# A change to a kernel

A Trainium2 kernel in raw Bass. Each change is traced through the code before it is run; then its result is given, and at the end why.

## The inputs

From the reference program:

~~~python
D_MODEL = 1024
BATCH = 1
SEQ = 256
DEPTH = 2
CHUNK = 64
NORM_EPS = 1e-6
ROPE_BASE = 10000.0
RET_HEADS = 4
RET_DK = 128
RET_DV = 128
RET_QK_W = RET_HEADS * RET_DK
RET_W = RET_HEADS * RET_DV
RET_GN_EPS = 1e-5
RWKV_HEAD = 64
RWKV_HEADS = 8
RWKV_W = RWKV_HEADS * RWKV_HEAD
RWKV_DECAY_LORA = 64
RWKV_AAA_LORA = 64
RWKV_GATE_LORA = 160
RWKV_GN_EPS = 64e-5
RWKV_SPLITS = (RWKV_W, 2 * RWKV_W, 3 * RWKV_W, 3 * RWKV_W + RWKV_DECAY_LORA, 3 * RWKV_W + RWKV_DECAY_LORA + RWKV_AAA_LORA)
RWKV_COLS = 3 * RWKV_W + RWKV_DECAY_LORA + RWKV_AAA_LORA + RWKV_GATE_LORA
MLA_HEADS = 8
MLA_Q_LORA = 256
MLA_KV_LORA = 128
MLA_NOPE = 64
MLA_ROPE = 32
MLA_V = 64
MLA_W = MLA_HEADS * MLA_V
Q_BLOCK = 128
N_BRANCH = 3
BRANCH_W = 512
IN_SIZES = (RET_QK_W, RET_QK_W, RET_W, RET_W, RWKV_COLS, MLA_Q_LORA, MLA_KV_LORA + MLA_ROPE, N_BRANCH * D_MODEL)
IN_SPLITS = tuple(np.cumsum(IN_SIZES)[:-1].tolist())
IN_COLS = sum(IN_SIZES)
D_FF = 2816
N_EXPERTS = 8
TOP_K = 2
~~~

The reference program's inputs, by name, type and shape:

~~~text
x: float32 [1, 256, 1024]
positions: int32 [1, 256]
attn_norm: float32 [2, 1024]
w_in: float32 [2, 1024, 7360]
rwkv_mu: float32 [2, 1824]
rwkv_w0: float32 [2, 512]
rwkv_w2: float32 [2, 64, 512]
rwkv_a0: float32 [2, 512]
rwkv_a2: float32 [2, 64, 512]
rwkv_g2: float32 [2, 160, 512]
rwkv_k_k: float32 [2, 512]
rwkv_k_a: float32 [2, 512]
rwkv_r_k: float32 [2, 8, 64]
rwkv_lnx_w: float32 [2, 512]
mla_q_norm: float32 [2, 256]
mla_w_qb: float32 [2, 256, 768]
mla_kv_norm: float32 [2, 128]
mla_w_kvb: float32 [2, 128, 1024]
w_branch: float32 [2, 3, 512, 1024]
w_o: float32 [2, 1024, 1024]
ffn_norm: float32 [2, 1024]
ffn_w_gate: float32 [1, 1024, 2816]
ffn_w_up: float32 [1, 1024, 2816]
ffn_w_down: float32 [1, 2816, 1024]
moe_router: float32 [1, 1024, 8]
moe_w_gate: float32 [1, 8, 1024, 3584]
moe_w_up: float32 [1, 8, 1024, 3584]
moe_w_down: float32 [1, 8, 3584, 1024]
final_norm: float32 [1024]
~~~

## The kernel

This version passes the check below. Parts that the changes do not touch are left out, as marked.

~~~python
import numpy as np
import concourse.bass as bass
from concourse import mybir
F32 = mybir.dt.float32
I32 = mybir.dt.int32
ALU = mybir.AluOpType
ACT = mybir.ActivationFunctionType
AX = mybir.AxisListType
P = 128
SEQ, D, DEPTH, CHUNK = 256, 1024, 2, 64
T = SEQ // P
KD = D // P
RH, RW = 4, 512
NH, HD, W = 8, 64, 512
LORA = 288
RWCOLS = 3 * W + LORA
NOPE, ROPE, QK = 64, 32, 96
# ... lines 18 to 21 left out
RING = 3
# ... lines 23 to 25 left out
HALF = SLOT // 2
# ... lines 27 to 36 left out
    at, width = packed_four(i // 4)
# ... lines 38 to 43 left out
def constants():
# ... lines 45 to 52 left out
    sc, tc = s % CHUNK, np.arange(CHUNK)[None, :]
# ... lines 54 to 56 left out
    lv = []
# ... lines 58 to 116 left out
IN_PANELS = [(C_RWKV + 1536, LORA), (C_RWKV, 512), (C_RWKV + 512, 512), (C_RWKV + 1024, 512),
             (0, 512), (512, 512), (1024, 512), (1536, 512), (C_MLA, MLAC)]
FFN_COLS = [512] * 5 + [256]
PAIRED = [4 * e + hp for hp in range(4) for e in range(2)]
def layer_jobs(l):
    A, V = "act", "vec"
# ... lines 123 to 129 left out
    out += [(f"mq{t}{u}", A) for t in range(T) for u in range(2)]
    out += [(f"oR{t}", A) for t in range(T)]
# ... lines 132 to 146 stand in the diff
        for lv in range(LEVELS):
            out += [(f"T{t}{lv}{g}", V) for g in range(2)]
# ... lines 149 to 155 stand in the diff
        else:
            out += [("S3", V), ("dU30", V), ("dU31", V), ("br211", V)]
# ... lines 158 to 171 left out
JOBS = layer_jobs(0) + layer_jobs(1)
JOB_AT = {n: i for i, (n, _) in enumerate(JOBS)}
def place_jobs():
    bank_of, before, last = {}, {}, {b: -1 for b in range(BANKS)}
# ... lines 176 to 185 left out
BANK_OF, BEFORE = place_jobs()
PANELS = panels()
# ... lines 188 to 231 left out
class Own:
# ... lines 233 to 235 left out
    def step(self, ins, sem=None):
        sem = sem or self.step_sem
        self.count[id(sem)] = self.count.get(id(sem), 0) + 1
        ins.then_inc(sem, 1)
        self.last = (sem, self.count[id(sem)])
    def free(self, ins, job):
        self.step(ins, self.freed_sem)
        assert JOBS[JOB_AT[job]][1] == self.name
        assert self.count[id(self.freed_sem)] == freed_count(JOB_AT[job], self.name), job
    def settle(self):
        self.eng.wait_ge(*self.last)
class Signals:
    def __init__(self, nc):
        new = nc.alloc_semaphore
# ... lines 250 to 259 left out
        self.i_hi_ready = new("i_hi_ready")
        self.i_lo_ready = new("i_lo_ready")
        self.i_half_used = new("i_half_used")
        self.i_x_hi_ready = new("i_x_hi_ready")
        self.i_x_lo_ready = new("i_x_lo_ready")
# ... lines 265 to 283 left out
        self.product_ready = new("product_ready")
# ... lines 285 to 287 left out
        self.vec_step = new("vec_step")
# ... lines 289 to 306 left out
        self.scan_in_ready = new("scan_in_ready")
# ... lines 308 to 311 left out
        self.ret_done = new("ret_done")
        self.qa_sumsq = new("qa_sumsq")
        self.qa_ready = new("qa_ready")
        self.mla_query_ready = new("mla_query_ready")
# ... lines 316 to 321 stand in the diff
        self.state_ready = new("state_ready")
        self.rwkv_done = new("rwkv_done")
# ... lines 324 to 355 left out
def build(nc, x, positions, all_gains, w_in, rwkv_mu, rwkv_w0, rwkv_w2, rwkv_a0, rwkv_a2, rwkv_g2, rwkv_k_k,
# ... lines 357 to 359 left out
    def sb(name, shape, dt=F32, where=None):
        size = -(-int(np.prod(shape[1:])) * 4 // 32) * 32
        if where is None:
            where = at[0]
            at[0] += size
        return nc.alloc_sbuf_tensor_at(name, shape, dt, offset=where)
# ... lines 366 to 371 left out
    stat = sb("stat", [P, 8, 16])
    den = sb("den", [P, NH, T])
    smax_at = at[0]
    smax = sb("smax", [P, NH, T])
# ... lines 376 to 383 left out
    hnT_at = at[0]
    hnT = sb("hnT", [P, KD, SEQ])
# ... lines 386 to 392 stand in the diff
    E = at[0] + -(at[0] + VEC_COLS * 4) % even
    at[0] = E
# ... lines 395 to 397 left out
    scratch = at[0]
    prev = sb("prev", [P, T, RWCOLS])
    kk = sb("kk", [P, T, W], where=scratch)
# ... lines 401 to 403 left out
    ec_at = at[0]
    ec = sb("ec", [P, T, W])
    enc = sb("enc", [P, T, W])
    gg = sb("gg", [P, T, W])
    y_rwkv = sb("y_rwkv", [P, T, W], where=hn_at)
    qa = sb("qa", [P, T, MLAC])
    B = at[0]
# ... lines 411 to 414 left out
    ix_hi = sb("ix_hi", [P, KD, SEQ], F32R, where=ec_at - 4096)
    ix_lo = sb("ix_lo", [P, KD, SEQ], F32R, where=ec_at + 4096)
    i_hi = sb("i_hi", [P, 4, HALF], F32R, where=B + 16384)
# ... lines 418 to 422 left out
    mv = sb("mv", [P, T, NH, NOPE], where=B + 43008)
    sm = sb("sm", [P, 2, 384], where=B + 47104)
    pT = sb("pT", [P, 2, 384], where=B + 50176)
# ... lines 426 to 438 left out
    zz = sb("zz", [P, W], where=B + 40960)
    uu = sb("uu", [P, T, W], where=B + 43008)
    nw = sb("nw", [P, 4, P], where=B + 47104)
    st = sb("st", [P, 3, 4, HD], where=B + 49152)
# ... lines 443 to 456 stand in the diff
    g_hi = [sb(f"g_hi{n}", [P, QUARTER], F32R, where=w) for n, w in enumerate(
        (B + 53248, E + 8320, E + 12416, ec_at - 4096, hn_at + 4096))]
    hmT_hi = sb("hmT_hi", [P, 22, SEQ], F32R, where=B)
    hmT_lo = sb("hmT_lo", [P, 22, SEQ], F32R, where=B + 22528)
# ... lines 461 to 484 left out
        where = small[0]
        small[0] += -(-int(np.prod(shape[1:])) * 4 // 32) * 32
        return sb(name, shape, dt, where=where)
# ... lines 488 to 507 left out
    ey_rows = nc.dram_tensor("ey_rows", [EY_ROWS, D], F32, kind="Internal").ap()
# ... lines 509 to 511 left out
    def C(name, a=0, b=None):
        o, n = CONST_AT[name]
        return cst[:, o + a:o + (n if b is None else b)]
# ... lines 515 to 517 left out
    def VEC(name, a=0, b=None):
        o, n = VEC_AT[name]
        return vec[:, o + a:o + (n if b is None else b)]
    def each(ap, n=T):
        return ap.unsqueeze(1).to_broadcast([ap.shape[0], n, ap.shape[1]])
    def wide(ap, n):
        return ap.unsqueeze(len(ap.shape)).to_broadcast(list(ap.shape) + [n])
    psum = nc.alloc_psum_tensor("bank", [P, BANKS * 512], F32)
# ... lines 526 to 530 left out
    slot_loaded = [nc.alloc_semaphore(f"slot{i}_loaded") for i in range(RING)]
# ... lines 532 to 534 left out
    def product(eng, job):
        eng.wait_ge(s.product_ready, JOB_AT[job] + 1)
        return banks[BANK_OF[job]]
    def read_out(eng, job):
        k = JOB_AT[job]
        eng.wait_ge(freed[JOBS[k][1]], freed_count(k, JOBS[k][1]))
    def used_up(n):
        kind, l, j, _ = PANELS[n]
# ... lines 543 to 550 left out
        width = FFN_COLS[q // 4] * 4 if q < 24 else FFN_COLS[(q - 24) // 2] // P * D // 2
        return ring[:, (FIRST_FFN + q // 2) % RING, width * (q % 2):width * (q % 2) + width], width
    NIN = 2 * len(IN_PANELS)
    def in_half(l, q, ring=ring):
        width = IN_PANELS[q // 2][1] * KD // 2
        return ring[:, (PANELS.index(("in", l, q // 2, 1))) % RING, width * (q % 2):width * (q % 2) + width], width
    def in_half_used(eng, l, q):
        if q % 2:
            eng.wait_ge(s.product_ready, JOB_AT[f"in{q // 2}_1.{l}"] + 1)
        else:
            eng.wait_ge(s.i_half_used, NIN // 2 * l + q // 2 + 1)
    def ffn_half_used(eng, q):
        if q < 24 and q % 2:
            eng.wait_ge(s.product_ready, JOB_AT[f"f{'gu'[q // 2 % 2]}{q // 4}1.0"] + 1)
# ... lines 565 to 568 left out
    def g_quarter_used(eng, l, n):
        if n % 4 == 3:
            eng.wait_ge(s.product_ready, JOB_AT[f"gt{n // 4 * 2 + 1}.{l}"] + 1)
# ... lines 572 to 592 left out
        at_, width = glu_bank(j, r), GROUPS[k] * n
# ... lines 594 to 608 left out
    def _(sp):
        sp.dma_start(cst[:, 0:P], const[:, 0:P]).then_inc(s.ident_loaded, 16)
        sp.dma_start(h[:, 0, :], x[0, 0:P, :]).then_inc(x_loaded[0], 16)
        def unit(e, j, u, opening, part=slice(0, 2 * HALF), sem=None):
            i = slot_of(opening, UNITS * j + u)
            src = moe_units[e, u:u + 1].rearrange("o q (p n) -> p (o q n)", p=P)
            sp.dma_start(slots[i][:, part], src[:, part]).then_inc(sem or unit_loaded[i], 16)
        def first_free(u):
            if u == 0:
                sp.wait_ge(s.product_ready, JOB_AT["br111.1"] + 1)
            elif u == 4:
                sp.wait_ge(s.merged_done, 2 * 2 * T)
            elif u == 5:
                read_out(sp, "gT11.1")
            elif u in (6, 7):
                sp.wait_ge(*used_up(NPAN - 8 + u))
            elif u == 8:
                sp.wait_ge(s.product_ready, JOB_AT["router.1"] + 1)
        for n, (kind, l, j, _) in enumerate(PANELS):
            if n == NPAN - 1:
                sp.wait_ge(s.rwkv_done, 2 * T)
                unit(slice(0, 1), 0, 0, True, slice(0, HALF), s.first_half_loaded)
            if n == RING:
                sp.dma_start(cst[:, P:], const[:, P:]).then_inc(s.const_loaded, 16)
            if n >= RING:
                sp.wait_ge(*used_up(n - RING))
            if n == PANELS.index(("gate", 0, 3, 1)):
                sp.dma_start(ey_rows[ALWAYS_STORED:EY_ROWS, :], zeros[:, :]).then_inc(s.ey_stored, 16)
            slot = ring[:, n % RING, :]
            sem = slot_loaded[n % RING]
            def cols(w, c0, width):
                k = w.shape[0] // P
                dst = slot[:, 0:k * width].rearrange("p (c n) -> p c n", c=k)
                sp.dma_start(dst, rows(w)[:, :, c0:c0 + width]).then_inc(sem, 16)
            if n < 2:
                c0, width = IN_PANELS[j]
                for part, loaded in ((slice(0, 4), s.early_loaded[n]), (slice(4, KD), sem)):
                    sp.dma_start(slot[:, part.start * width:part.stop * width].rearrange("p (c n) -> p c n", c=4),
                                 rows(w_in[l])[:, part, c0:c0 + width]).then_inc(loaded, 16)
                    if n == 0 and part.start == 0:
                        sp.dma_start(h[:, 1, :], x[0, P:2 * P, :]).then_inc(x_loaded[1], 16)
# ... lines 650 to 653 left out
            elif kind == "lora":
                sp.dma_start(slot[0:64, 0:512], rwkv_w2[l]).then_inc(sem, 16)
                sp.dma_start(slot[64:128, 0:512], rwkv_a2[l]).then_inc(sem, 16)
                sp.dma_start(slot[:, 512:1024], rwkv_g2[l, 0:128, :]).then_inc(sem, 16)
                for t in range(T):
                    sp.dma_start(slot[32 * t:32 * t + 32, 1024:1536], rwkv_g2[l, 128:160, :]).then_inc(sem, 16)
# ... lines 660 to 665 stand in the diff
                for part, loaded in ((slice(0, 4), s.o_half_loaded), (slice(4, KD), sem)):
                    sp.dma_start(slot[:, part.start * 512:part.stop * 512].rearrange("p (c n) -> p c n", c=4),
                                 rows(w_o[l])[:, part, 512:1024]).then_inc(loaded, 16)
            elif kind == "o":
# ... lines 670 to 676 left out
        for u in range(UNITS):
            if u == SLOTS:
                sp.wait_ge(s.ey_stored, 16)
            if u < SLOTS:
                first_free(u)
            else:
                sp.wait_ge(s.half_done, freed_by(True, u))
            unit(slice(0, 1), 0, u, True, slice(0 if u else HALF, 2 * HALF))
        sp.wait_ge(s.pairs_ready, 1)
        sp.wait_ge(s.items_ready, 1)
        sp_last = sp.value_load(pairs_of[0:1, 0:1], min_val=PAIRS - 1, max_val=ITEMS // 2 - 1)
        def item_units(e, pair, j, opening, stored, last=False):
            for u in range(UNITS):
                sp.wait_ge(s.half_done, pair * (2 * HALVES) + freed_by(opening, UNITS * j + u))
# ... lines 691 to 695 left out
                if u == 7:
                    row, k = stored
                    rows_, groups = CAP[k], GROUPS[k]
                    sp.wait_ge(s.ey_ready, pair * 2 + (j + 1))
                    for p in range(4):
                        dst = ey_rows[bass.ds(row, rows_), 256 * p:256 * p + 256]
# ... lines 702 to 713 left out
        for t in range(T):
            for u in range(2):
                cols = slice(512 * u, 512 * u + 512)
                sp.wait_ge(s.fin_ready, 2 * t + u + 1)
                sp.dma_start(out[0, t * P:(t + 1) * P, cols], fin[:, t, cols]).then_inc(s.out_stored, 16)
        sp.wait_ge(s.out_stored, 16 * 2 * T)
    @block.gpsimd
    def _(pool):
# ... lines 722 to 737 left out
        for l in range(DEPTH):
            if l:
                pool.wait_ge(s.merged_done, 2 * T * l)
            for name, w in (("mu", rwkv_mu[l]), ("w0", rwkv_w0[l]), ("a0", rwkv_a0[l]), ("k_k", rwkv_k_k[l]),
# ... lines 742 to 745 left out
                pool.dma_start(VEC(name), w.partition_broadcast(P)).then_inc(
# ... lines 747 to 774 left out
            for n in range(4, 16):
                g_panel_loaded(pool, l, n)
                if n == 7:
                    pool.wait_ge(s.scan_in_ready, l + 1)
# ... lines 779 to 785 left out
        pool.wait_ge(s.product_ready, JOB_AT["yT11.1"] + 1)
# ... lines 787 to 814 left out
    def _(act):
        own = Own(act, "act", s.act_step, s.freed_act)
        A = nc.scalar
# ... lines 818 to 823 left out
        def copy_out(job, dst, cols=None, rows_=P, scale=1.0):
            b = product(act, job)
            src = b[0:rows_, 0:cols or 512]
            if len(dst.shape) == 3:
                src = src.rearrange("p (a b) -> p a b", a=dst.shape[1])
            own.free(A.activation(dst, src, ACT.Copy, scale=scale), job)
# ... lines 830 to 832 left out
        for l in range(DEPTH):
# ... lines 834 to 850 left out
            for t in range(T):
# ... lines 852 to 854 left out
                for u in range(2):
                    four, tok = slice(4 * u, 4 * u + 4), slice(t * P, (t + 1) * P)
# ... lines 857 to 864 left out
            for j, (c0, width) in enumerate(IN_PANELS):
# ... lines 866 to 870 left out
                for t in range(T):
                    if j < 4:
                        o = 1536 if j == 0 else 512 * (j - 1)
                        dst = pr[:, t, o:o + width]
                    elif j < 8:
                        dst = raw[:, j - 4, t, :]
                    else:
                        dst = qa[:, t, :]
# ... lines 879 to 909 left out
            for t in range(T):
                own.step(A.activation(hn[:, 0, 384 * t:384 * t + 256], qa[:, t, 0:256], ACT.Square,
                                      accum_out=stat[:, 2, 2 * t:2 * t + 1]), s.qa_sumsq)
                own.step(A.activation(hn[:, 0, 384 * t + 256:384 * t + 384], qa[:, t, 256:384], ACT.Square,
                                      accum_out=stat[:, 2, 2 * t + 1:2 * t + 2]), s.qa_sumsq)
# ... lines 915 to 923 stand in the diff
            if l == 0:
                act.wait_ge(s.gain_loaded, 16)
            for t in range(T):
                b = product(act, f"cT{t}.{l}")
# ... lines 928 to 970 left out
            def gate(g):
                n, u, t = BRANCHES[g // 4], g // 2 % 2, g % 2
                b = product(act, f"gt{g}.{l}")
                own.free(A.activation(sigs[n][:, u, t, :], b[:], ACT.Sigmoid, scale=factor(2 * l, t)), f"gt{g}.{l}")
            for u in range(4):
                copy_out(f"mT0{u}.{l}", mqT[0:QK, 2 * u:2 * u + 2, :], rows_=QK)
            for u in range(4):
# ... lines 978 to 995 stand in the diff
            def turned_tile(t):
                b, tok = product(act, f"yT1{t}.{l}"), slice(t * P, (t + 1) * P)
# ... lines 998 to 1019 left out
            for t in range(T):
                for hp in range(4):
                    copy_out(f"kT{t}{hp}.{l}", tT[:, hp, :])
# ... lines 1023 to 1030 stand in the diff
                    copy_out(f"B{t}{u}.{l}", rows_of[:, heads, :], PACKED * (heads.stop - heads.start))
                if t == 0:
# ... lines 1033 to 1043 left out
                copy_out(f"Z{t}.{l}", zz[:])
                for c in range(2):
# ... lines 1046 to 1053 stand in the diff
                for n in range(4 if t else 0):
                    k_high(n)
                for e in range(2):
                    copy_out(f"Y{t}{e}.{l}", y_rwkv[:, t, :].rearrange("p (a b d) -> p a b d", a=4, b=2)[:, :, e, :],
# ... lines 1058 to 1079 left out
            for t in range(T):
# ... lines 1081 to 1087 left out
                for u in range(2 if l == 0 else 0):
                    four, tok = slice(4 * u, 4 * u + 4), slice(t * P, (t + 1) * P)
# ... lines 1090 to 1131 left out
        A.activation(den[:, 0, 0:1], C("ident", 0, 1), ACT.Silu).then_inc(s.ey_ready, 1)
# ... lines 1133 to 1174 left out
    def _(pe):
        M, TR = nc.tensor.matmul, nc.tensor.transpose
        ident = C("ident")
        used = [0]
        def bank(job):
            k = BEFORE[job]
            if k >= 0:
                e = JOBS[k][1]
                pe.wait_ge(freed[e], freed_count(k, e))
            return banks[BANK_OF[job]]
# ... lines 1185 to 1195 left out
        def done(ins):
            ins.then_inc(s.product_ready, 1)
# ... lines 1198 to 1209 left out
        def project(job, lhs, slot, k, width, t, c0=0, row=None):
# ... lines 1211 to 1216 left out
        def three(dst, x, hi, lo, c, t, cols, start, stop):
            tok = slice(t * P, (t + 1) * P)
            for n, (a, v) in enumerate(((x[0], hi), (x[0], lo), (x[1], hi))):
                ins = M(dst, a[:, c, tok], v[:, cols], start=start and n == 0, stop=stop and n == 2,
                        skip_group_check=True)
            return ins
        def keep_on(dst, n):
            for _ in range(n):
                M(dst[:, 0:128], ident, ident, start=True, stop=True)
        pe.wait_ge(s.ident_loaded, 16)
        keep_on(bank("nT00.0"), 5)
        for l in range(DEPTH):
            for t in range(T):
                if l:
# ... lines 1231 to 1237 left out
            for j, (_, width) in enumerate(IN_PANELS):
# ... lines 1239 to 1246 left out
                bs = [bank(f"in{j}_{t}.{l}") for t in range(T)]
                order = [(r, t) for t in range(T) for r in range(2)] if j == 0 else \
                    [(r, t) for r in range(2) for t in range(T)]
                for r, t in order:
                    q = 2 * j + r
                    lo, _ = in_half(l, q, ring_lo)
                    if j == 0:
                        pe.wait_ge(s.i_x_lo_ready, 2 * T * l + 2 * t + r + 1)
                    pe.wait_ge(s.i_lo_ready, NIN * l + q + 1)
                    for c in range(4):
                        ins = three(bs[t][:, 0:width], (ix_hi, ix_lo), i_hi[:, (q + 1) % 4, :], lo, 4 * r + c, t,
                                    slice(width * c, width * c + width), r + c == 0, r == 1 and c == 3)
                    if r:
                        done(ins)
                    elif t == T - 1:
                        ins.then_inc(s.i_half_used, 1)
            slot = panel("lora")
# ... lines 1264 to 1290 left out
            slot = panel("mla")
# ... lines 1292 to 1322 left out
            def gate_units(a, b_):
                for m in range(a, b_):
                    n, r = m // 4, m % 4
                    t, c = (r % 2, r // 2) if n % 4 == 3 else (r // 2, r % 2)
                    if m % 16 == 0:
                        gates[:] = [panel_of("gate", l, m // 16)]
                        for i in range(T):
                            bank(f"gt{n // 2 + i}.{l}")
                    if r == 0:
                        pe.wait_ge(s.g_lo_ready, QUARTERS * l + n + 1)
                    x = 2 * (n % 4) + c
                    dst = banks[BANK_OF[f"gt{n // 4 * 2 + t}.{l}"]]
                    ins = three(dst[:], (gx_hi, gx_lo), g_hi[G_PLACE[n]], g_quarter(l, n, ring_lo), x, t,
                                slice(512 * c, 512 * c + 512), x == 0, x == KD - 1)
                    if x == KD - 1:
                        done(ins)
                    elif r == 3:
                        ins.then_inc(s.g_used, 1)
# ... lines 1341 to 1355 left out
            scan_in = ((kk, 0), (pr, 0), (ab, 0), (pr, 512))
            def turn_mixer_inputs(t):
                for hp in range(4):
                    b = bank(f"kT{t}{hp}.{l}")
# ... lines 1360 to 1412 stand in the diff
                    bank(f"br{n}{u}{t}.{l}")
                dst = banks[BANK_OF[f"br{n}{u}{t}.{l}"]]
                for c in range(a, b_):
                    ins = M(dst[:], yT[n][:, c, t * P:(t + 1) * P], slot[:, D * c + 512 * u:D * c + 512 * u + 512],
                            start=c == 0, stop=c == 3, skip_group_check=True)
                if b_ == 4:
                    done(ins)
            def branch(n, slot, u, t):
# ... lines 1421 to 1427 stand in the diff
                for hp in range(4):
                    read_out(pe, f"kT{t}{hp}.{l}")
                    bs = [bank(f"M{t}{4 * e + hp}.{l}") for e in range(2)]
# ... lines 1431 to 1437 left out
                                if a and c:
                                    done(ins)
# ... lines 1440 to 1445 stand in the diff
                    done(M(bank(f"B{t}{u}.{l}")[:, 0:PACKED * (heads.stop - heads.start)], C("same_block"),
                           rows_of[:, heads, :], start=True, stop=True))
                gate_units(*((50, 64), (72, 80))[t])
# ... lines 1449 to 1495 left out
                bs = [bank(f"W{t}{c}.{l}") for c in range(2)]
# ... lines 1497 to 1514 left out
                def state_sum(n):
                    o = chunks[n % 2]
                    b = bank(f"S{n + 1}.{l}")
                    for hp in range(4):
                        for e in range(2):
                            hh = slice((2 * hp + e) * 64, (2 * hp + e) * 64 + 64)
                            dst = b[64 * e:64 * e + 64, 64 * hp:64 * hp + 64]
# ... lines 1522 to 1525 left out
                if t:
                    pe.wait_ge(s.rwkv_done, T * l + 1)
# ... lines 1528 to 1534 stand in the diff
                for i in range(NH):
                    hh = slice(64 * i, 64 * i + 64)
# ... lines 1537 to 1558 left out
                bs = [bank(f"Y{t}{e}.{l}") for e in range(2)]
                for e, b in enumerate(bs):
                    for hp in range(4):
                        hh = slice((2 * hp + e) * 64, (2 * hp + e) * 64 + 64)
                        for ch in chunks:
                            dst = b[ch, 64 * hp:64 * hp + 64]
                            M(dst, m1[ch, 4 * e + hp, 192:256], vcol[ch, hh], start=hp == 0, stop=False,
                              skip_group_check=True)
                            ins = M(dst, m1[ch, 4 * e + hp, 64:128], uu[ch, t, hh], start=False, stop=hp == 3,
                                    skip_group_check=True)
# ... lines 1569 to 1579 left out
                (last[1] or last[0]).then_inc(s.product_ready, 2)
# ... lines 1581 to 1612 left out
            pe.wait_ge(s.rwkv_done, T * (l + 1))
# ... lines 1614 to 1635 left out
            if l == 0:
# ... lines 1637 to 1646 left out
                for j in range(6):
                    w_ = FFN_COLS[j]
                    for g, jobs in enumerate(("fg", "fu")):
                        used[0] += 1
                        bs = [bank(f"{jobs}{j}{t}.0") for t in range(T)]
# ... lines 1652 to 1713 left out
        read_out(pe, max((n for n in BANK_OF if BANK_OF[n] == 7), key=JOB_AT.get))
# ... lines 1715 to 1858 left out
    def _(dve):
        own = Own(dve, "vec", s.vec_step, s.freed_vec)
        V = nc.vector
        step, settle, free = own.step, own.settle, own.free
        def tt(out_, a, b, op):
            return V.tensor_tensor(out_, a, b, op)
# ... lines 1865 to 1901 left out
        for l in range(DEPTH):
            if l == 0:
                dve.wait_ge(s.gain_loaded, 16)
            def in_lo(q):
                src, width = in_half(l, q)
                dve.wait_ge(s.i_hi_ready, NIN * l + q + 1)
                lo, _ = in_half(l, q, ring_lo)
                step(tt(lo, src, i_hi[:, (q + 1) % 4, 0:width].bitcast(F32), ALU.subtract), s.i_lo_ready)
            def ix_low(t, u):
                four, tok = slice(4 * u, 4 * u + 4), slice(t * P, (t + 1) * P)
                dve.wait_ge(s.i_x_hi_ready, 2 * T * l + 2 * t + u + 1)
# ... lines 1913 to 2009 left out
            def g_low(n):
                if n < 4 or n > 15:
                    dve.wait_ge(s.act_g_hi_ready, 12 * l + (n if n < 4 else n - 12) + 1)
                else:
                    dve.wait_ge(s.pool_g_hi_ready, 12 * l + n - 3)
                step(tt(g_quarter(l, n, ring_lo), g_quarter(l, n), g_hi[G_PLACE[n]][:].bitcast(F32), ALU.subtract),
                     s.g_lo_ready)
# ... lines 2017 to 2041 left out
            dve.wait_ge(s.product_ready, JOB_AT[f"pc.{l}"] + 1)
# ... lines 2043 to 2050 left out
            step(tt(ab[:], ab[:], enc[:], ALU.mult))
            g_low(3)
# ... lines 2053 to 2090 stand in the diff
                gate = sigs[n][:, u, t, :]
                read_out(dve, f"gt{4 * BRANCHES.index(n) + 2 * u + t}.{l}")
                free(tt(gate, b[:], gate, ALU.mult), f"br{n}{u}{t}.{l}")
# ... lines 2094 to 2101 left out
            def turned_low(t):
                tok = slice(t * P, (t + 1) * P)
                lo, hi = yT1_lo[:, :, tok], yT1_hi[:, :, tok].bitcast(F32)
# ... lines 2105 to 2115 left out
                    step(tt(gT_lo[:, part[0], part[1]], gT[:, part[0], part[1]],
                            gT_hi[:, part[0], part[1]].bitcast(F32), ALU.subtract), s.m_lo_ready)
# ... lines 2118 to 2134 stand in the diff
                        wide(stat[:, 5, 8:16], HD), ALU.mult))
                settle()
                step(tt(bonus, bonus, gate_, ALU.mult))
                settle()
                step(tt(gate_, gate_, VEC("lnx"), ALU.mult))
            for t in range(T):
# ... lines 2141 to 2176 left out
                for g in range(2):
                    four = slice(4 * g, 4 * g + 4)
                    step(tt(xt[:, four, :].rearrange("p h (k i) -> p h k i", i=DIAG),
                            xc[:, four, :].unsqueeze(2).to_broadcast([P, 4, CHUNK // DIAG, DIAG]),
                            C("chunk_block").rearrange("p (k i) -> p k i", i=DIAG).unsqueeze(1)
# ... lines 2182 to 2187 stand in the diff
                    for g in range(2):
                        four = slice(4 * g, 4 * g + 4)
# ... lines 2190 to 2195 stand in the diff
                            if name == "X" and lv == LEVELS - 1:
                                continue
                            b = product(dve, f"{name}{t}{lv}{g}.{l}")
# ... lines 2199 to 2258 left out
            def ffn_low(q):
                src, width = ffn_half(q)
                dve.wait_ge(s.f_hi_ready, q + 1)
                lo, _ = ffn_half(q, ring_lo)
# ... lines 2263 to 2267 left out
            def fx_low(t, u):
                four, tok = slice(4 * u, 4 * u + 4), slice(t * P, (t + 1) * P)
# ... lines 2270 to 2367 left out
        def gathered_out(k):
            dve.wait_ge(s.gathered, 2 * k + 2)
            o = CAP[0] * k
            tt(xg[:, 4:KD, o:o + CAP[k]], banks[7].rearrange("p (c n) -> p c n", c=4)[:, :, 0:CAP[k]],
               wide(gains[:, 1, 1, 4:KD], CAP[k]), ALU.mult).then_inc(s.vec_xg_ready, 1)
        def pair_out(pair):
            for u, (c0, n) in enumerate(((3, 3), (6, 2))):
                dve.wait_ge(s.gathered, pair * 3 + (6 + u))
                tt(xg[:, c0:c0 + n, :], banks[1 + u][:, 0:n * SEL].rearrange("p (c n) -> p c n", c=n),
                   wide(gains[:, 1, 1, c0:c0 + n], SEL), ALU.mult).then_inc(s.vec_xg_ready, 1)
        gathered_out(0)
        b = product(dve, "count.1")
        step(stt(out=e8(1), in0=b[:, 0:NE], scalar=8.0, in1=C("order"), op0=ALU.mult, op1=ALU.subtract))
# ... lines 2381 to 2418 left out
        V.tensor_copy(it_f[:, 5:6], C("ident", 0, 1)).then_inc(s.glu_ready, 1)
        V.tensor_copy(it_f[:, 6:7], C("ident", 0, 1)).then_inc(s.eht_ready, 1)
# ... lines 2421 to 2646 left out
~~~

## The check

Each version is built for the chip and then run in the instruction-level simulator with its race detector on. The run must end, and the outputs must be finite and agree with the reference within bounds. A version can fail by a data race, a semaphore race, a deadlock, NaN or inf, wrong values, a read of memory that it has not written, or a refusal by the build. The simulator fills memory that was never written with NaN and refuses most reads of bytes that still belong to an earlier tile.

## Change 1, to the kernel above

~~~diff
--- before.py
+++ after.py
@@ -132,15 +132,15 @@
     out += [(f"mk{t}{u}", A) for t in range(T) for u in range(2)]
     out += [(f"cum{t}", A) for t in range(T)] + [("pc", A)]
     out += [(f"mT{q}{u}", A) for q in range(2) for u in range(4)] + [("gt0", A), ("gt1", A)]
-    for i in range(NH + 2):
-        out += [(f"sM{i}", V)] * (i < NH) + [(f"pT{i - 1}", A)] * (0 < i <= NH)
-        out += [(f"kT0{hp}", A) for hp in range(4)] * (i > NH)
-        out += [(f"oM{i - 2}", V)] * (i > 1)
-        out += [(f"gt{2 + i // 8 * 2 + t}", A) for t in range(T if i == 3 or i > NH else 0)]
+    for i in range(NH + 1):
+        out += [(f"sM{i}", V)] if i < NH else [(f"kT0{hp}", A) for hp in range(4)]
+        out += [(f"gt{2 + i // 8 * 2 + t}", A) for t in range(T if i in (3, NH) else 0)]
+        out += [(f"oP{(i - 3) // 2}", A)] * (i > 2 and i % 2)
+        out += [(f"pT{i - 1}", A)] * (i > 0)
     out += [("yT00", A), ("yT01", A)]
     for t in range(T):
         out += [(f"kT1{hp}", A) for hp in range(4)] * t
-        out += [(f"M{t}{i}", V) for i in PAIRED] + [(f"br0{t}{t}", V)]
+        out += [(f"M{t}{i}", V) for i in PAIRED] + [(f"br0{t}{t}", V)] + [("oP3", A)] * (t == 0)
         out += [(f"B{t}{u}", A) for u in range(len(SPREAD))]
         out += [("gt8", A), ("gt9", A), ("br210", V)] if t else [("gt6", A), ("gt7", A)]
         out += [(f"I{t}{g}", A) for g in range(2)]
@@ -149,7 +149,7 @@
             for g in range(2):
                 out += [(f"X{t}{lv}{g}", V)] * (lv < LEVELS - 1) + [(f"XT{t}{lv}{g}", V)]
         out += [(("br001", "br201")[t], V), (f"Z{t}", A)] + [(f"W{t}{c}", A) for c in range(2)]
-        out += [("yT10", A), ("dU20", V), ("dU21", V)] if t else [("yT20", A), ("yT21", A)]
+        out += [("yT10", A), ("dU20", V), ("dU21", V)] if t else []
         out += [(f"U{t}", A)]
         if t == 0:
             out += [("S1", V), ("br010", V), ("dU10", V), ("dU11", V), ("br200", V), ("S2", V)]
@@ -316,6 +316,7 @@
         self.mla_key_ready = new("mla_key_ready")
         self.masked_ready = new("masked_ready")
         self.prob_ready = new("prob_ready")
+        self.scaled_ready = new("scaled_ready")
         self.merged_done = new("merged_done")
         self.blocks_ready = new("blocks_ready")
         self.x_ready = new("x_ready")
@@ -386,7 +387,6 @@
     hn_at = at[0]
     hn = sb("hn", [P, T, D])
     y_ret = sb("y_ret", [P, T, W], where=hn_at)
-    y_mla = sb("y_mla", [P, T, W], where=hn_at + 4096)
     ring_at = at[0]
     ring = sb("ring", [P, RING, SLOT])
     ring_lo = sb("ring_lo", [P, RING, SLOT], F32R, where=ring_at)
@@ -443,14 +443,14 @@
     merged = sb("merged", [P, T, D], where=B)
     sigs = [sb(f"sig{n}", [P, 2, T, 512], where=w) for n, w in enumerate((E, E + 8192, ec_at))]
     assert VEC_AT["lnx"][0] * 4 >= 16384
-    yT = {n: sb(f"yT{n}", [P, 4, SEQ], where=w) for n, w in ((0, scratch + 4096), (2, ec_at - 4096))}
+    yT = {n: sb(f"yT{n}", [P, 4, SEQ], where=w) for n, w in ((0, scratch + 4096), (2, hn_at + 4096))}
     yT1_hi = sb("yT1_hi", [P, 4, SEQ], F32R, where=scratch)
-    yT1_lo = sb("yT1_lo", [P, 4, SEQ], F32R, where=hn_at + 4096)
+    yT1_lo = sb("yT1_lo", [P, 4, SEQ], F32R, where=ec_at - 4096)
     gT_hi = sb("gT_hi", [P, KD, SEQ], F32R, where=B + 16384)
     gT_lo = sb("gT_lo", [P, KD, SEQ], F32R, where=B + 8192)
     gT = sb("gT", [P, KD, SEQ], where=hnT_at)
     k_hi = [sb(f"k_hi{n}", [P, QUARTER], F32R, where=w) for n, w in enumerate(
-        (B + 24576, B + 28672, B + 32768, B + 36864, B + 40960, scratch + 8192, B + 53248, ec_at - 4096))]
+        (B + 24576, B + 28672, B + 32768, B + 36864, B + 40960, scratch + 8192, B + 53248, hn_at + 4096))]
     k_hi_last = {n: sb(f"k_hi_last{n}", [P, QUARTER], F32R, where=w) for n, w in ((5, B + 45056), (7, B + 49152))}
     gx_hi = sb("gx_hi", [P, KD, SEQ], F32R, where=B + 16384)
     gx_lo = sb("gx_lo", [P, KD, SEQ], F32R, where=hnT_at)
@@ -660,6 +660,9 @@
             elif kind == "mla":
                 sp.dma_start(slot[:, 0:1536].rearrange("p (c n) -> p c n", c=2), rows(mla_w_qb[l])).then_inc(sem, 16)
                 sp.dma_start(slot[:, 1536:2560], mla_w_kvb[l]).then_inc(sem, 16)
+            elif kind == "branch" and j == 2:
+                sp.dma_start(slot.rearrange("p (c n) -> p c n", c=4), w_branch[l, j].rearrange("(c p) n -> p c n", p=P))\
+                    .then_inc(sem, 16)
             elif kind == "branch":
                 cols(w_branch[l, j], 0, D)
             elif kind == "o" and j:
@@ -915,9 +918,9 @@
             act.wait_ge(s.knsq_ready, l + 1)
             own.step(A.activation(stat[:, 1, :], stat[:, 1, :], ACT.Sqrt))
             own.step(A.activation(stat[:, 2, 0:4], stat[:, 2, 0:4], ACT.Sqrt), s.knroot_ready)
-            copy_out(f"g0.{l}", gg[:, 0, :])
             own.step(A.activation(gx_hi[:], hnT[:], ACT.Copy), s.gx_hi_ready)
-            copy_out(f"g1.{l}", gg[:, 1, :])
+            for t in range(T):
+                copy_out(f"g{t}.{l}", gg[:, t, :])
             for t in range(T):
                 for q in range(2):
                     copy_out(f"rT{q}{t}.{l}", qkT[:, q, :, t, :])
@@ -978,18 +981,24 @@
                 copy_out(f"mT1{u}.{l}", mkT[u // 2][0:QK, 2 * (u % 2):2 * (u % 2) + 2, :], rows_=QK)
             gate(0)
             gate(1)
-            for i in range(NH + 1):
+            def latent_out(k):
+                copy_out(f"oP{k}.{l}", yT[2][:, k, :], SEQ)
+            def probs_out(i):
+                copy_out(f"pT{i}.{l}", pT[:, i % 2, :], 384)
+            for i in range(NH):
                 if i < NH:
                     act.wait_ge(s.masked_ready, NH * l + i + 1)
                     own.step(A.activation(sm[:, i % 2, 0:128], sm[:, i % 2, 0:128], ACT.Exp,
                                           bias=smax[:, i, 0:1], accum_out=den[:, i, 0:1]))
                     own.step(A.activation(sm[:, i % 2, 128:384], sm[:, i % 2, 128:384], ACT.Exp,
                                           bias=smax[:, i, 1:2], accum_out=den[:, i, 1:2]), s.prob_ready)
-                if i:
-                    copy_out(f"pT{i - 1}.{l}", pT[:, (i - 1) % 2, :], 384)
                 if i == 3:
                     gate(2)
                     gate(3)
+                if i > 2 and i % 2:
+                    latent_out((i - 3) // 2)
+                if i:
+                    probs_out(i - 1)
             def gn_root(m, c0):
                 act.wait_ge(s.gn_var_ready, 3 * l + m + 1)
                 own.step(A.activation(stat[:, 4, c0:c0 + 8], stat[:, 4, c0:c0 + 8], ACT.Sqrt), s.gn_root_ready)
@@ -1023,8 +1032,11 @@
                 if t == 0:
                     gate(4)
                     gate(5)
+                    probs_out(NH - 1)
                 for u in range(2 if t == 0 else 0):
                     copy_out(f"yT0{u}.{l}", yT[0][:, 2 * u:2 * u + 2, :])
+                if t == 0:
+                    latent_out(3)
                 if t:
                     gn_root(1, 0)
                 for u, heads in enumerate(SPREAD):
@@ -1046,8 +1058,6 @@
                     copy_out(f"W{t}{c}.{l}", nw[:, :, CHUNK * c:CHUNK * c + CHUNK], 256, scale=-1.0)
                 if t:
                     turned_tile(0)
-                for u in range(0 if t else 2):
-                    copy_out(f"yT2{u}.{l}", yT[2][:, 2 * u:2 * u + 2, :])
                 copy_out(f"U{t}.{l}", uu[:, t, :])
                 for n in (22, 23) if t else (19,):
                     g_high(n)
@@ -1360,53 +1370,49 @@
                     for i, (src, c0) in enumerate(scan_in):
                         ins = TR(b[:, i * P:(i + 1) * P], src[:, t, c0 + hp * P:c0 + (hp + 1) * P], ident)
                     done(ins)
-            for i in range(NH + 2):
-                if i > NH:
-                    pe.wait_ge(s.scan_in_ready, l + 1)
-                    turn_mixer_inputs(0)
+            def latent_values(k):
+                read_out(pe, f"pT{2 * k + 1}.{l}")
+                b = bank(f"oP{k}.{l}")
+                for c in range(T):
+                    for e in range(2):
+                        ins = M(b[64 * e:64 * e + 64, P * c:SEQ], mv[:, c, 2 * k + e, :],
+                                pT[:, e, SEQ * c:SEQ + P * c], start=c == 0, stop=c == 1, skip_group_check=True)
+                done(ins)
+            for i in range(NH + 1):
                 if i < NH:
                     b = bank(f"sM{i}.{l}")
                     keys = mkT[i // 4][0:QK, i % 4, :]
                     M(b[:, 0:128], mqT[0:QK, i, 0:128], keys[:, 0:128], start=True, stop=True)
                     done(M(b[:, 128:384], mqT[0:QK, i, 128:256], keys, start=True, stop=True))
-                if i < NH:
-                    gate_units(16 + 4 * i, 18 + 4 * i)
-                if 0 < i <= NH:
-                    pe.wait_ge(s.prob_ready, NH * l + i)
+                    gate_units(16 + 4 * i, 20 + 4 * i if i < NH - 1 else 18 + 4 * i)
+                else:
+                    pe.wait_ge(s.scan_in_ready, l + 1)
+                    turn_mixer_inputs(0)
+                    gate_units(46, 48)
+                if i > 2 and i % 2:
+                    latent_values((i - 3) // 2)
+                if i:
+                    pe.wait_ge(s.scaled_ready, NH * l + i)
                     b = bank(f"pT{i - 1}.{l}")
                     for c in range(3):
                         ins = TR(b[:, c * P:(c + 1) * P], sm[:, (i - 1) % 2, c * P:(c + 1) * P], ident)
                     done(ins)
-                if i > 1:
-                    k = i - 2
-                    read_out(pe, f"pT{k}.{l}")
-                    b = bank(f"oM{k}.{l}")
-                    M(b[:, 0:64], pT[:, k % 2, 0:128], mv[:, 0, k, :], start=True, stop=True)
-                    M(b[:, 64:128], pT[:, k % 2, 128:256], mv[:, 0, k, :], start=True, stop=False)
-                    done(M(b[:, 64:128], pT[:, k % 2, 256:384], mv[:, 1, k, :], start=False, stop=True))
-                if i < NH - 1:
-                    gate_units(18 + 4 * i, 20 + 4 * i)
-            gate_units(46, 48)
             chunks = [slice(CHUNK * c, CHUNK * c + CHUNK) for c in range(2)]
             def by_chunk(b, cols, left, right):
                 for ch in chunks:
                     ins = M(b[ch, cols], left[ch, :], right[ch, :], start=True, stop=True)
                 return ins
-            def branch_in(n):
-                if n == 2:
-                    read_out(pe, f"oM{NH - 1}.{l}")
-                else:
-                    pe.wait_ge(s.ret_done, l + 1)
+            def turn_retention():
+                pe.wait_ge(s.ret_done, l + 1)
                 for u in range(2):
-                    b = bank(f"yT{n}{u}.{l}")
+                    b = bank(f"yT0{u}.{l}")
                     for i in range(2):
                         for t in range(T):
-                            ins = TR(b[:, 256 * i + 128 * t:256 * i + 128 * t + 128],
-                                     (y_ret, None, y_mla)[n][:, t, 2 * u + i:W:4], ident)
+                            ins = TR(b[:, 256 * i + 128 * t:256 * i + 128 * t + 128], y_ret[:, t, 2 * u + i:W:4], ident)
                     done(ins)
             def branch_slot(n):
                 slot = panel_of("branch", l, n)
-                read_out(pe, f"yT{n}1.{l}" if n != 1 else f"yT10.{l}")
+                read_out(pe, ("yT01", "yT10", "oP3")[n] + f".{l}")
                 return slot
             def branch_part(n, u, t, slot, a, b_):
                 if a == 0:
@@ -1421,7 +1427,7 @@
                 branch_part(n, u, t, slot, 0, 4)
             for t in range(T):
                 if t == 0:
-                    branch_in(0)
+                    turn_retention()
                 else:
                     turn_mixer_inputs(1)
                     gate_units(68, 70)
@@ -1440,6 +1446,8 @@
                 if t == 0:
                     ret_slot = branch_slot(0)
                 branch(0, ret_slot, t, t)
+                if t == 0:
+                    latent_values(3)
                 gate_units(*((48, 50), (70, 72))[t])
                 for u, heads in enumerate(SPREAD):
                     pe.wait_ge(s.blocks_ready, 2 * (T * l + t) + (heads.stop - 1) // 4 + 1)
@@ -1528,7 +1536,6 @@
                     transpose_tile(f"yT10.{l}", y_rwkv, 0, 0, 4)
                     correction(2)
                 else:
-                    branch_in(2)
                     gate_units(64, 66)
                 read_out(pe, f"Z{t}.{l}")
                 b = bank(f"U{t}.{l}")
@@ -2053,38 +2060,39 @@
             step(tt(k, k, enc[:], ALU.mult), s.scan_in_ready)
             g_low(4)
             g_low(5)
-            for i in range(NH + 2):
-                if i < NH:
-                    b = product(dve, f"sM{i}.{l}")
-                    if i > 1:
-                        dve.wait_ge(s.product_ready, JOB_AT[f"pT{i - 2}.{l}"] + 1)
-                    sc = float(QK) ** -0.5
-                    m = sm[:, i % 2, :]
-                    step(V.scalar_tensor_tensor(out=m[:, 0:128], in0=b[:, 0:128], scalar=sc, in1=C("mla_mask"),
-                                                op0=ALU.mult, op1=ALU.add))
-                    step(V.tensor_scalar(m[:, 128:256], b[:, 128:256], sc, None, ALU.mult))
-                    free(V.scalar_tensor_tensor(out=m[:, 256:384], in0=b[:, 256:384], scalar=sc, in1=C("mla_mask"),
-                                                op0=ALU.mult, op1=ALU.add), f"sM{i}.{l}")
-                    settle()
-                    step(V.reduce_max(smax[:, i, 0:1], m[:, 0:128], AX.X))
-                    step(V.reduce_max(smax[:, i, 1:2], m[:, 128:384], AX.X))
-                    settle()
-                    step(V.tensor_scalar(smax[:, i, :], smax[:, i, :], -1.0, None, ALU.mult), s.masked_ready)
-                if i <= NH:
-                    g_low(6 + i)
+            def scale_probs(i):
+                dve.wait_ge(s.prob_ready, NH * l + i + 1)
+                step(V.reciprocal(den[:, i, :], den[:, i, :]))
+                settle()
+                for t, keys in enumerate((slice(0, P), slice(P, 384))):
+                    step(V.tensor_scalar(sm[:, i % 2, keys], sm[:, i % 2, keys], den[:, i, t:t + 1], None, ALU.mult),
+                         s.scaled_ready if t else None)
+            for i in range(NH):
+                b = product(dve, f"sM{i}.{l}")
+                if i > 1:
+                    dve.wait_ge(s.product_ready, JOB_AT[f"pT{i - 2}.{l}"] + 1)
+                sc = float(QK) ** -0.5
+                m = sm[:, i % 2, :]
+                step(V.scalar_tensor_tensor(out=m[:, 0:128], in0=b[:, 0:128], scalar=sc, in1=C("mla_mask"),
+                                            op0=ALU.mult, op1=ALU.add))
+                step(V.tensor_scalar(m[:, 128:256], b[:, 128:256], sc, None, ALU.mult))
+                free(V.scalar_tensor_tensor(out=m[:, 256:384], in0=b[:, 256:384], scalar=sc, in1=C("mla_mask"),
+                                            op0=ALU.mult, op1=ALU.add), f"sM{i}.{l}")
+                settle()
+                step(V.reduce_max(smax[:, i, 0:1], m[:, 0:128], AX.X))
+                step(V.reduce_max(smax[:, i, 1:2], m[:, 128:384], AX.X))
+                settle()
+                step(V.tensor_scalar(smax[:, i, :], smax[:, i, :], -1.0, None, ALU.mult), s.masked_ready)
+                if i:
+                    scale_probs(i - 1)
+                g_low(6 + i)
                 if i == 1:
                     group_scale(y_ret[:], 0, P, 3 * l)
                 if i == 2:
                     dve.wait_ge(s.silu_g_ready, l + 1)
                     step(tt(y_ret[:], y_ret[:], raw[:, 3, :, :], ALU.mult), s.ret_done)
-                if i > 1:
-                    j = i - 2
-                    dve.wait_ge(s.prob_ready, NH * l + j + 1)
-                    step(V.reciprocal(den[:, j, :], den[:, j, :]))
-                    b = product(dve, f"oM{j}.{l}")
-                    settle()
-                    free(tt(y_mla[:, :, 64 * j:64 * j + 64], b[:, 0:128].rearrange("p (t e) -> p t e", t=T),
-                            wide(den[:, j, :], HD), ALU.mult), f"oM{j}.{l}")
+            scale_probs(NH - 1)
+            g_low(6 + NH)
             g_low(7 + NH)
             def gated(n, u, t):
                 b = product(dve, f"br{n}{u}{t}.{l}")
@@ -2118,17 +2126,20 @@
             def finish_tile(t):
                 one = slice(t, t + 1)
                 group_scale(y_rwkv[:, one, :], 8 * t, HD, 3 * l + 1 + t)
-                y, bonus = y_rwkv[:, t, :], kk[:, 0, :]
+                y = y_rwkv[:, t, :]
                 if t:
                     step(tt(y, y, tmp[:, 0, :], ALU.add), s.rwkv_done)
-                    return
-                step(tt(y, y, VEC("lnx"), ALU.mult))
-                step(tt(bonus.rearrange("p (g e) -> p g e", e=HD), v[:, t, :].rearrange("p (g e) -> p g e", e=HD),
-                        wide(stat[:, 5, 8 * t:8 * t + 8], HD), ALU.mult))
+                else:
+                    step(tt(y, y, VEC("lnx"), ALU.mult))
+            def add_bonus():
+                y, bonus = y_rwkv[:, 0, :], kk[:, 0, :]
+                step(tt(bonus.rearrange("p (g e) -> p g e", e=HD), v[:, 0, :].rearrange("p (g e) -> p g e", e=HD),
+                        wide(stat[:, 5, 0:8], HD), ALU.mult))
                 settle()
                 step(tt(y, y, bonus, ALU.add))
-                settle()
-                step(tt(y, y, gg[:, t, :], ALU.mult), s.rwkv_done)
+            def times_gate():
+                y = y_rwkv[:, 0, :]
+                step(tt(y, y, gg[:, 0, :], ALU.mult), s.rwkv_done)
             def last_factors():
                 bonus, gate_ = tmp[:, 0, :], gg[:, 1, :]
                 step(tt(bonus.rearrange("p (g e) -> p g e", e=HD), v[:, 1, :].rearrange("p (g e) -> p g e", e=HD),
@@ -2182,6 +2193,7 @@
                             .to_broadcast([P, 4, CHUNK // DIAG, DIAG]), ALU.mult), s.x_ready)
                 if t:
                     step(add_gated(2, 1, 0))
+                    add_bonus()
                 else:
                     g_low(16)
                 for lv in range(LEVELS):
@@ -2190,6 +2202,8 @@
                         b = product(dve, f"T{t}{lv}{g}.{l}")
                         free(tt(t1[:, four, :], b[:, 0:4 * CHUNK].rearrange("p (i n) -> p i n", i=4),
                                 each(C("levels", lv * CHUNK, lv * CHUNK + CHUNK), 4), ALU.mult), f"T{t}{lv}{g}.{l}")
+                    if t and lv == 0:
+                        times_gate()
                     for g in range(2):
                         four = slice(4 * g, 4 * g + 4)
                         for x_, name in ((xi, "X"), (xt, "XT")):
~~~

### Trace

1. Hunks in order.
- Job list: `sM`, `kT0`, `gt`, `oP`, `pT` are reordered; `oM` and `yT20/yT21` go; `oP3` follows `br000`.
- `scaled_ready` is added.
- `y_mla` goes; `yT[2]` and `k_hi7` move to `hn_at + 4096`, `yT1_lo` to `ec_at - 4096`.
- Branch panel 2 loads as `(c p) n`.
- ACT: `gx_hi` is written before `g0` is copied; `latent_out` and `probs_out` come in; the `yT2` copies go.
- PE: `latent_values` writes pair banks; `pT` waits on `scaled_ready`; `branch_in(2)` goes.
- DVE: `scale_probs` scales `sm`; `oM` handling goes; `finish_tile(0)` is split into `add_bonus` and `times_gate`, which run in tile 1.

2. Does PE issue in job order? i=0: `sM0`, units 16–19. i=3: `sM3`, units 28–31 (n=7; r=2 ends `gt2`, r=3 ends `gt3`), `oP0`, `pT2`. i=7: `sM7`, units 44–45, `oP2`, `pT6`. i=8: four `kT0`, units 46–47 ending `gt4`, `gt5`, then `pT7`. Then `yT00`, `yT01`, the `M` jobs, `br000`, `oP3`, `B`. The list gives the same sequence, so every `product_ready` number is right.

3. Does ACT free in that order? At i=3: gates 2 and 3, `oP0`, `pT2`. After the loop: `kT0`, gates 4 and 5, `probs_out(NH - 1)`, `yT0`, `latent_out(3)`, `B`. It agrees with the list and the assertion in `free`.

4. Latent product shapes. c=0: `b[64e:64e+64, 0:256]` with `pT[:, e, 0:256]`; c=1: columns 128:256 with `pT[:, e, 256:384]`. Blocks 0 and 1 are queries 0 and 1 against key tile 0, block 2 is query tile 1 against key tile 1. The stationary `mv[:, c, 2k+e, :]` is 128x64. The two `start` writes fall in different quadrants (partitions 0–63 and 64–127), so by the Trainium skill's PSUM page neither clears the other's written bits.

5. Feature order: partition 64e+d of chunk k is feature 128k+64e+d, which is row p of chunk c=k in `"(c p) n -> p c n"`. Four chunks of 1024 is 4096 elements, the same as a 512-wide input panel over KD=8. SLOT's own line is left out.

6. Is `pT` overwritten early? `pT2` goes to slot 0 by `probs_out(2)`, after ACT's `latent_out(0)` has waited for `oP0`; the last reader is complete. `pT3` goes to slot 1 at i=4, later still. `oP3` waits `read_out` of `pT7`, and one ACT copy order covers `pT6`.

7. Is `sm` safe? DVE at i waits for the `pT{i-2}` product before rewriting slot i%2, and that transpose waited for `scaled_ready` i-1. `scale_probs(i-1)` waits `prob_ready` i, given by ACT's iteration i-1. With i=2: `pT0` needs `scaled_ready` 1, which DVE gave in iteration 1. No cycle. The reciprocal is settled before `den` is used as scalar.

8. Gate quarters: PE at i uses n=4+i; DVE had made 4 and 5 beforehand and makes 6+i at iteration i, two ahead. The order does not starve.

9. Moved buffers. `g_hi` place 4 also lies at `hn_at + 4096`. Formerly `y_mla` was written there after `oM0` at i=2; now the first write follows `oP0` at i=3, with n=7 finished, so early tenants are clear. Reuse of place 4 for n=16 to 19 depends on `G_PLACE`, which is left out. `yT1_lo` takes `ec_at - 4096` in tile 1, when the old `yT[2]` already held it. `k_hi7` follows `yT[2]`, so its guard moves with it.

10. `gx_hi` ahead of `g0`: the input-panel readers of `B + 16384` are behind the `in8` copies; other tenants there during the LoRA products stand in left-out lines.

11. `finish_tile(0)` and `add_bonus`. The old tail was `step(tt(y, y, bonus, ALU.add))`, `settle()`, `step(tt(y, y, gg...))`. In the new code the `lnx` multiply is followed by `bonus`, whose `settle()` waits for a later DVE increment, so the add sees the `lnx` result. `kk[:, 0, :]` as scratch is clear of tile 1's transposes, which read `src[:, 1, ...]`; `yT1_hi` over it comes after `rwkv_done`.

12. Does anything order `times_gate` after the add? In tile 1 DVE issues `add_bonus()`, whose last instruction writes `y_rwkv[:, 0, :]` with a step on `vec_step` and no settle after it. Then, at lv=0, come for g=0 and g=1 `product(dve, T10g)` and a `free(...)` into `t1`; then `times_gate()` reads and writes the same `y`. No `settle()` or wait on `vec_step` stands among these lines.

13. Could the two product waits supply the order indirectly? `product` waits only for PE's `product_ready`. PE's T products follow `x_ready`, stepped on `xt` before `add_bonus`. Bank waits count `freed_vec` increments from `free` calls; the add is a plain step, and no `free` comes between it and the first T. `free(T100)` lies after it and could serve only if T101 waited for it, but T100 and T101 are a pair whose banks would have to coincide; `place_jobs` is left out. Nothing printed carries a completion of the add back to DVE.

14. Does one queue suffice? The Trainium skill's VectorE page says the drain does not make a same-engine read-after-write safe without a semaphore. It also says one intervening DVE op removed the stale read on silicon, and two frees intervene. That makes stale values unlikely, yet not an ordering by semaphore. This kernel settles every such dependency printed, including the removed `settle()` between exactly these two instructions. A race detector that needs those settles would see the `y` add and `y` multiply unordered.

15. PE takes `rwkv_done` from `times_gate` at T*l+1 in tile 1, after the level loop, so moving it makes no deadlock.

16. Weighing: attention, job order and buffer exchange hold in what is printed. The lost settle between `add_bonus` and `times_gate` is the one fault found, present on every schedule unless the bank placement orders it by chance. The forecast is a data race on `y_rwkv[:, 0, :]` in layer 0, tile 1.

Verdict before the run: it fails with a data race (chance of passing: 33 in 100).

### Result

The version failed with a data race.

~~~text
RaceCondition: Single-core race (core 0)
READ(y_rwkv_77) without proper synchronization with prior op WRITE(y_rwkv_77) which is DVE instruction #339, but this READ is only synchronized with DVE instructions through #338.
Prior Instruction I-14216 : DVE TensorTensor wait:S[vec_step]>=197 out=[dt.float32@y_rwkv_77_set:[[1024, 128], [1, 512]]] in=[dt.float32@y_rwkv_77_set:[[1024, 128], [1, 512]], dt.float32@kk_70_set:[[1024, 128], [1, 512]]] op=AluOpType.add  update:S[vec_step]++1
Current Instruction I-14221 : DVE TensorTensor out=[dt.float32@y_rwkv_77_set:[[1024, 128], [1, 512]]] in=[dt.float32@y_rwkv_77_set:[[1024, 128], [1, 512]], dt.float32@gg_76_set:[[1024, 128], [1, 512]]] op=AluOpType.mult  update:S[rwkv_done]++1
~~~

## Trying a fix

Step 12 found this fault: DVE #339 (I-14216) is the add in `add_bonus`, and I-14221 is the multiply in `times_gate`, ordered only through #338. The repair must supply a completion wait; `settle()` directly before the multiply restores the removed one and keeps the split.

~~~diff
--- before.py
+++ after.py
@@ -2140,4 +2140,5 @@
             def times_gate():
                 y = y_rwkv[:, 0, :]
+                settle()
                 step(tt(y, y, gg[:, 0, :], ALU.mult), s.rwkv_done)
             def last_factors():
~~~

The wait covers the second `T` free, which follows the add on the in-order DVE queue; the `sM` code already settles earlier writes through such a free. No increment, job number or space changes, and DVE waits only for its own issued work, so no deadlock arises. The remaining risk is a later fault in the moved `yT[2]`, `yT1_lo` or `k_hi7` buffers, hidden by the first stop. Their old tenants were similar, so passing is likely. Chance of passing: 85 in 100.

The patched version passed the check.

The run confirms that the `settle()` in `times_gate` closes the race and that no further fault shows in the simulator; the patched version was not run on a chip. The patch cures the fault and keeps the split. Its wait reaches past the add to the second `T` free, so those frees can no longer overlap the multiply. A `settle()` at the end of `add_bonus` would wait for the add alone, but that place was not tried.

## Why change 1 failed

The deciding rule is on the Trainium skill's VectorE page: the drain does not make a same-engine read-after-write safe, and AWS's compiler treats one as needing a semaphore. Before the change, a `settle()` in `finish_tile` stood between the add and the multiply; the change moved the add to `add_bonus` and the multiply to `times_gate` and left no wait that covers the add between them.

On a chip the page reports that one intervening DVE op removed the stale read, and two stand here, so stale data is unlikely but not run; the page gives that as a measurement, not a guarantee.

The trace in hindsight. The forecast was right. Step 12 decided it. Step 13 left one door open, that T100 and T101 might share a bank; `place_jobs` is left out, and the message closes the door, since it shows that neither product wait carried the add's completion back to DVE. Step 14 weighed the intervening DVE ops as the page does.

Step 9 says "`k_hi7` follows `yT[2]`, so its guard moves with it": the two share one place before and after the change, so a wait on the readers of `yT[2]` would serve both, but no printed line shows that wait. Steps 9 and 10 rest on left-out lines for `G_PLACE` and the earlier tenants of `B + 16384`; the patched version keeps the placements and the `gx_hi` order, and it passed.

To carry over. When a change splits a chain of dependent VectorE instructions into separate functions, check that each read-after-write across the new boundary still has a wait that covers the write, such as a `settle()`; waits on TensorE products in between need not cover the last write.
